# Loading the last token group of the first-layer input tile by tile, with earlier squaring and scaling of those tiles

A Trainium2 kernel in raw Bass, reviewed for correctness before it was run.

## The reference

~~~python
import functools
import jax, jax.numpy as jnp
from jax import lax
import numpy as np
D_MODEL = 1024
BATCH = 1
SEQ = 128
DEPTH = 2
DEC_BATCH = 1
DEC_SEQ = 1024
PAST_LEN = 256
GRID_W = 64
N_EVEN = (DEPTH + 1) // 2
N_ODD = DEPTH // 2
MOD_CHUNKS = 6
EPS = 1e-6
CONV_DIM = D_MODEL // 2
CONV_W = 3
N_Q_HEADS = 8
N_KV_HEADS = 2
GQA_GROUP = N_Q_HEADS // N_KV_HEADS
HEAD_DIM = (D_MODEL // 2) // N_Q_HEADS
WINDOW = 128
ATTN_BLOCK = 128
ROPE_BASE = 10000.0
AB_IN = 3 * CONV_DIM + (N_Q_HEADS + 2 * N_KV_HEADS) * HEAD_DIM
AB_OUT = CONV_DIM + N_Q_HEADS * HEAD_DIM
GLA_HEADS = 4
GLA_DK = (D_MODEL // 2) // GLA_HEADS
GLA_DV = D_MODEL // GLA_HEADS
GLA_RANK = 16
GLA_GATE_NORM = 16.0
GLA_CHUNK = 64
GLA_IN = 2 * GLA_HEADS * GLA_DK + 2 * GLA_HEADS * GLA_DV + 2 * GLA_RANK
D_FF = 4 * D_MODEL
NEG_INF = -1e30
kernel_name = 'hybrid_diffusion_conv_swa_gla_step'
def rms_norm(x, g):
    xf = x.astype(jnp.float32)
    y = xf * lax.rsqrt(jnp.mean(xf * xf, axis=-1, keepdims=True) + EPS)
    return (y * g.astype(jnp.float32)).astype(x.dtype)
def modulation(cond, w, b):
    m = jax.nn.silu(cond) @ w + b
    return [t[:, None, :] for t in jnp.split(m, MOD_CHUNKS, axis=-1)]
def sq_relu_mlp(h, w1, w2):
    return jnp.square(jax.nn.relu(h @ w1)) @ w2
def adaln_layer(x, cond, mod_w, mod_b, norm_g, w1, w2, mixer):
    sh1, sc1, gt1, sh2, sc2, gt2 = modulation(cond, mod_w, mod_b)
    h = rms_norm(x, norm_g[0]) * (1 + sc1) + sh1
    mix, aux = mixer(h)
    x = x + gt1 * rms_norm(mix, norm_g[1])
    h = rms_norm(x, norm_g[2]) * (1 + sc2) + sh2
    x = x + gt2 * rms_norm(sq_relu_mlp(h, w1, w2), norm_g[3])
    return x, aux
def short_conv(u, w):
    n = u.shape[1]
    pad = CONV_W // 2
    up = jnp.pad(u, ((0, 0), (pad, pad), (0, 0)))
    out = up[:, 0:n] * w[0]
    for i in range(1, CONV_W):
        out = out + up[:, i:i + n] * w[i]
    return out
def axial_rope(x):
    n = x.shape[1]
    rows = n // GRID_W
    pos_r = jnp.repeat(jnp.arange(rows), GRID_W)
    pos_c = jnp.tile(jnp.arange(GRID_W), rows)
    half = HEAD_DIM // 2
    quarter = half // 2
    inv = ROPE_BASE ** (-(jnp.arange(quarter, dtype=jnp.float32) * 2.0 / half))
    def rot(xa, pos):
        ang = pos.astype(jnp.float32)[:, None] * inv[None, :]
        cos = jnp.cos(ang)[None, :, None, :].astype(x.dtype)
        sin = jnp.sin(ang)[None, :, None, :].astype(x.dtype)
        x1, x2 = xa[..., :quarter], xa[..., quarter:]
        return jnp.concatenate([x1 * cos - x2 * sin, x2 * cos + x1 * sin], axis=-1)
    return jnp.concatenate([rot(x[..., :half], pos_r), rot(x[..., half:], pos_c)], axis=-1)
def sink_softmax(logits, sink):
    sb = jnp.broadcast_to(sink[:, :, None, None], logits.shape[:-1] + (1,))
    p = jax.nn.softmax(jnp.concatenate([logits, sb], axis=-1), axis=-1)
    return p[..., :-1]
def ctx_attention(q, k, v, sink):
    b, s = q.shape[:2]
    nb = s // ATTN_BLOCK
    scale = HEAD_DIM ** -0.5
    qb = q.reshape(b, nb, ATTN_BLOCK, N_KV_HEADS, GQA_GROUP, HEAD_DIM).swapaxes(0, 1)
    sink_f = sink.astype(jnp.float32).reshape(N_KV_HEADS, GQA_GROUP)
    def one_block(qblk):
        sc = jnp.einsum('bqhgd,bkhd->bhgqk', qblk, k, preferred_element_type=jnp.float32) * scale
        p = sink_softmax(sc, sink_f).astype(v.dtype)
        return jnp.einsum('bhgqk,bkhd->bqhgd', p, v)
    o = lax.map(one_block, qb)
    return o.swapaxes(0, 1).reshape(b, s, N_Q_HEADS * HEAD_DIM)
def latent_attention(q, k, v, k_ctx, v_ctx, sink):
    b, n = q.shape[:2]
    nb = n // ATTN_BLOCK
    scale = HEAD_DIM ** -0.5
    qb = q.reshape(b, nb, ATTN_BLOCK, N_KV_HEADS, GQA_GROUP, HEAD_DIM)
    def bands(t):
        tp = jnp.pad(t, ((0, 0), (ATTN_BLOCK, ATTN_BLOCK), (0, 0), (0, 0)))
        tp = tp.reshape(b, nb + 2, ATTN_BLOCK, N_KV_HEADS, HEAD_DIM)
        return jnp.concatenate([tp[:, :-2], tp[:, 1:-1], tp[:, 2:]], axis=2)
    kb, vb = bands(k), bands(v)
    blk = jnp.arange(nb)[:, None, None]
    qi = jnp.arange(ATTN_BLOCK)[None, :, None]
    kj = jnp.arange(3 * ATTN_BLOCK)[None, None, :]
    qpos = blk * ATTN_BLOCK + qi
    kpos = (blk - 1) * ATTN_BLOCK + kj
    valid = (jnp.abs(kpos - qpos) <= WINDOW) & (kpos >= 0) & (kpos < n)
    s_loc = jnp.einsum('bnqhgd,bnkhd->bnhgqk', qb, kb, preferred_element_type=jnp.float32) * scale
    s_loc = jnp.where(valid[None, :, None, None], s_loc, NEG_INF)
    s_ctx = jnp.einsum('bnqhgd,bphd->bnhgqp', qb, k_ctx, preferred_element_type=jnp.float32) * scale
    sink_f = sink.astype(jnp.float32).reshape(N_KV_HEADS, GQA_GROUP)
    p = sink_softmax(jnp.concatenate([s_loc, s_ctx], axis=-1), sink_f).astype(v.dtype)
    n_loc = 3 * ATTN_BLOCK
    o = (jnp.einsum('bnhgqk,bnkhd->bnqhgd', p[..., :n_loc], vb)
         + jnp.einsum('bnhgqp,bphd->bnqhgd', p[..., n_loc:], v_ctx))
    return o.reshape(b, n, N_Q_HEADS * HEAD_DIM)
def ab_split(h, w_in, conv_w):
    b, n, _ = h.shape
    z = h @ w_in
    c = CONV_DIM
    qd = N_Q_HEADS * HEAD_DIM
    kd = N_KV_HEADS * HEAD_DIM
    gate_b, gate_c, xin = z[..., :c], z[..., c:2 * c], z[..., 2 * c:3 * c]
    o = 3 * c
    q = z[..., o:o + qd].reshape(b, n, N_Q_HEADS, HEAD_DIM)
    k = z[..., o + qd:o + qd + kd].reshape(b, n, N_KV_HEADS, HEAD_DIM)
    v = z[..., o + qd + kd:].reshape(b, n, N_KV_HEADS, HEAD_DIM)
    conv_out = gate_b * short_conv(gate_c * xin, conv_w)
    return conv_out, q, k, v
def ab_context_mixer(h, w_in, conv_w, sink, w_out):
    conv_out, q, k, v = ab_split(h, w_in, conv_w)
    attn = ctx_attention(q, k, v, sink)
    return jnp.concatenate([conv_out, attn], axis=-1) @ w_out, (k, v)
def ab_latent_mixer(h, k_ctx, v_ctx, w_in, conv_w, sink, w_out):
    conv_out, q, k, v = ab_split(h, w_in, conv_w)
    attn = latent_attention(axial_rope(q), axial_rope(k), v, k_ctx.astype(v.dtype), v_ctx.astype(v.dtype), sink)
    return jnp.concatenate([conv_out, attn], axis=-1) @ w_out, None
def gla_split(h, w_in, gate_w, gate_b):
    b, n, _ = h.shape
    z = h @ w_in
    qk = GLA_HEADS * GLA_DK
    vd = GLA_HEADS * GLA_DV
    q = z[..., :qk]
    k = z[..., qk:2 * qk]
    v = z[..., 2 * qk:2 * qk + vd]
    og = z[..., 2 * qk + vd:2 * qk + 2 * vd]
    rf = z[..., 2 * qk + 2 * vd:2 * qk + 2 * vd + GLA_RANK]
    rb = z[..., 2 * qk + 2 * vd + GLA_RANK:]
    def heads(t, d):
        return t.reshape(b, n, GLA_HEADS, d).transpose(0, 2, 1, 3)
    def log_gate(r, i):
        return jax.nn.log_sigmoid((r @ gate_w[i] + gate_b[i]).astype(jnp.float32)) / GLA_GATE_NORM
    return (heads(q, GLA_DK) * GLA_DK ** -0.5, heads(k, GLA_DK), heads(v, GLA_DV), og,
            heads(log_gate(rf, 0), GLA_DK), heads(log_gate(rb, 1), GLA_DK))
def gla_chunk_scan(q, k, v, g, s0):
    b, hh, n, _ = q.shape
    nc = n // GLA_CHUNK
    def chunks(t):
        return t.astype(jnp.float32).reshape(b, hh, nc, GLA_CHUNK, t.shape[-1]).transpose(2, 0, 1, 3, 4)
    causal = jnp.tril(jnp.ones((GLA_CHUNK, GLA_CHUNK), dtype=bool))[:, :, None]
    def step(S, inp):
        qc, kc, vc, gc = inp
        bc = jnp.cumsum(gc, axis=2)
        o = jnp.einsum('bhcd,bhde->bhce', qc * jnp.exp(bc), S)
        diff = bc[:, :, :, None, :] - bc[:, :, None, :, :]
        decay = jnp.exp(jnp.where(causal, diff, -jnp.inf))
        att = jnp.einsum('bhid,bhijd->bhij', qc, decay * kc[:, :, None, :, :])
        o = o + jnp.einsum('bhij,bhje->bhie', att, vc)
        bl = bc[:, :, -1:, :]
        S = (jnp.exp(bl[:, :, 0, :])[..., None] * S
             + jnp.einsum('bhcd,bhce->bhde', kc * jnp.exp(bl - bc), vc))
        return S, o
    S, o = lax.scan(step, s0.astype(jnp.float32), (chunks(q), chunks(k), chunks(v), chunks(g)))
    return o.transpose(1, 2, 0, 3, 4).reshape(b, hh, n, GLA_DV), S
def gla_mixer(q, k, v, og, gf, gb, s0f, s0b, norm_g, w_out):
    b, _, n, _ = q.shape
    of, sf = gla_chunk_scan(q, k, v, gf, s0f)
    rev = lambda t: jnp.flip(t, axis=2)
    ob, sb = gla_chunk_scan(rev(q), rev(k), rev(v), rev(gb), s0b)
    o = (of + rev(ob)).transpose(0, 2, 1, 3)
    o = rms_norm(o, norm_g).reshape(b, n, GLA_HEADS * GLA_DV).astype(og.dtype) * jax.nn.silu(og)
    return o @ w_out, sf, sb
def gla_context_mixer(h, w_in, gate_w, gate_b, norm_g, w_out):
    q, k, v, og, gf, gb = gla_split(h, w_in, gate_w, gate_b)
    s0 = jnp.zeros((h.shape[0], GLA_HEADS, GLA_DK, GLA_DV), jnp.float32)
    out, sf, sb = gla_mixer(q, k, v, og, gf, gb, s0, s0, norm_g, w_out)
    return out, (sf, sb)
def gla_latent_mixer(h, s0f, s0b, w_in, gate_w, gate_b, norm_g, w_out):
    q, k, v, og, gf, gb = gla_split(h, w_in, gate_w, gate_b)
    out, _, _ = gla_mixer(q, k, v, og, gf, gb, s0f, s0b, norm_g, w_out)
    return out, None
def setup_inputs(seed: int = 0) -> dict:
    key = jax.random.key(seed)
    ks = jax.random.split(key, 24)
    f32 = jnp.float32
    def nrm(k, shape, s):
        return jax.random.normal(k, shape, f32) * s
    return {
        'x_prompt': nrm(ks[0], (BATCH, SEQ, D_MODEL), 1.0),
        'x_sample': nrm(ks[1], (DEC_BATCH, DEC_SEQ, D_MODEL), 1.0),
        'cache_k': nrm(ks[2], (DEC_BATCH, N_EVEN, PAST_LEN, N_KV_HEADS, HEAD_DIM), 1.0),
        'cache_v': nrm(ks[3], (DEC_BATCH, N_EVEN, PAST_LEN, N_KV_HEADS, HEAD_DIM), 1.0),
        'state_fwd': nrm(ks[4], (DEC_BATCH, N_ODD, GLA_HEADS, GLA_DK, GLA_DV), 0.5),
        'state_bwd': nrm(ks[5], (DEC_BATCH, N_ODD, GLA_HEADS, GLA_DK, GLA_DV), 0.5),
        'c': nrm(ks[6], (DEC_BATCH, D_MODEL), 1.0),
        'c_ctx': nrm(ks[7], (D_MODEL,), 1.0),
        'mod_w': nrm(ks[8], (DEPTH, D_MODEL, MOD_CHUNKS * D_MODEL), D_MODEL ** -0.5),
        'mod_b': nrm(ks[9], (DEPTH, MOD_CHUNKS * D_MODEL), 0.02),
        'norm_g': 1.0 + nrm(ks[10], (DEPTH, 4, D_MODEL), 0.05),
        'ab_w_in': nrm(ks[11], (N_EVEN, D_MODEL, AB_IN), D_MODEL ** -0.5),
        'conv_w': nrm(ks[12], (N_EVEN, CONV_W, CONV_DIM), CONV_W ** -0.5),
        'attn_sink': nrm(ks[13], (N_EVEN, N_Q_HEADS), 1.0),
        'ab_w_out': nrm(ks[14], (N_EVEN, AB_OUT, D_MODEL), AB_OUT ** -0.5),
        'gla_w_in': nrm(ks[15], (N_ODD, D_MODEL, GLA_IN), D_MODEL ** -0.5),
        'gla_gate_w': nrm(ks[16], (N_ODD, 2, GLA_RANK, GLA_HEADS * GLA_DK), GLA_RANK ** -0.5),
        'gla_gate_b': nrm(ks[17], (N_ODD, 2, GLA_HEADS * GLA_DK), 0.1),
        'gla_norm_g': 1.0 + nrm(ks[18], (N_ODD, GLA_DV), 0.05),
        'gla_w_out': nrm(ks[19], (N_ODD, GLA_HEADS * GLA_DV, D_MODEL), (GLA_HEADS * GLA_DV) ** -0.5),
        'mlp_w1': nrm(ks[20], (DEPTH, D_MODEL, D_FF), D_MODEL ** -0.5),
        'mlp_w2': nrm(ks[21], (DEPTH, D_FF, D_MODEL), D_FF ** -0.5),
    }
def reference(x_prompt, x_sample, cache_k, cache_v, state_fwd, state_bwd, c, c_ctx,
              mod_w, mod_b, norm_g, ab_w_in, conv_w, attn_sink, ab_w_out,
              gla_w_in, gla_gate_w, gla_gate_b, gla_norm_g, gla_w_out, mlp_w1, mlp_w2):
    x = x_prompt
    cond_ctx = c_ctx[None, :]
    ks, vs, sfs, sbs = [], [], [], []
    for l in range(DEPTH):
        j = l // 2
        if l % 2 == 0:
            mixer = functools.partial(ab_context_mixer, w_in=ab_w_in[j], conv_w=conv_w[j],
                                      sink=attn_sink[j], w_out=ab_w_out[j])
        else:
            mixer = functools.partial(gla_context_mixer, w_in=gla_w_in[j], gate_w=gla_gate_w[j],
                                      gate_b=gla_gate_b[j], norm_g=gla_norm_g[j], w_out=gla_w_out[j])
        x, aux = adaln_layer(x, cond_ctx, mod_w[l], mod_b[l], norm_g[l], mlp_w1[l], mlp_w2[l], mixer)
        if l % 2 == 0:
            ks.append(aux[0])
            vs.append(aux[1])
        else:
            sfs.append(aux[0])
            sbs.append(aux[1])
    y_prompt = x
    new_cache_k = jnp.stack(ks, axis=1)
    new_cache_v = jnp.stack(vs, axis=1)
    new_state_fwd = jnp.stack(sfs, axis=1)
    new_state_bwd = jnp.stack(sbs, axis=1)
    x = x_sample
    for l in range(DEPTH):
        j = l // 2
        if l % 2 == 0:
            mixer = functools.partial(ab_latent_mixer, k_ctx=cache_k[:, j], v_ctx=cache_v[:, j],
                                      w_in=ab_w_in[j], conv_w=conv_w[j], sink=attn_sink[j], w_out=ab_w_out[j])
        else:
            mixer = functools.partial(gla_latent_mixer, s0f=state_fwd[:, j], s0b=state_bwd[:, j],
                                      w_in=gla_w_in[j], gate_w=gla_gate_w[j], gate_b=gla_gate_b[j],
                                      norm_g=gla_norm_g[j], w_out=gla_w_out[j])
        x, _ = adaln_layer(x, c, mod_w[l], mod_b[l], norm_g[l], mlp_w1[l], mlp_w2[l], mixer)
    y_sample = x
    return (y_prompt, y_sample, new_cache_k, new_cache_v, new_state_fwd, new_state_bwd)
_drawn_inputs = setup_inputs
def setup_inputs(seed=0):
    import zlib
    import numpy as np
    out = dict(_drawn_inputs(seed))
    spreads = {}
    factors = {'cache_k': 3.552,
     'cache_v': 3.131,
     'state_fwd': 25.86,
     'state_bwd': 29.274,
     'attn_sink': 8.0,
     'gla_norm_g': 8.595}
    for name, (base, spread) in spreads.items():
        noise = np.random.default_rng([zlib.crc32(name.encode()), seed]).standard_normal(out[name].shape)
        drawn = base * np.exp(spread * noise) if base else spread * noise
        out[name] = __import__('jax').numpy.asarray(drawn.astype(out[name].dtype))
    for name, factor in factors.items():
        out[name] = (out[name] * factor).astype(out[name].dtype)
    return out
~~~

## The kernel before

This version passed the check below.

Parts that the change does not touch are left out, as marked.

~~~python
from contextlib import ExitStack, contextmanager
import numpy as np
import concourse.bass as bass
from concourse import mybir
ALU = mybir.AluOpType
ACT = mybir.ActivationFunctionType
F32 = mybir.dt.float32
F32R = mybir.dt.float32r
U8 = mybir.dt.uint8
AX_X = mybir.AxisListType.X
P = 128
D = 1024
DC = D // P
TILES = 9
TOK = TILES * P
GROUPS = 3
GT = TILES // GROUPS
GN = GT * P
LAT = TOK - P
EPS = 1e-6
KINDS = 6
CONV = D // 2
CC = CONV // P
HD = 64
PAST = 256
FF = 4 * D
NF = FF // P
AB_IN = 2304
GH = 4
DV = 256
RANK = 16
ZR = 2 * RANK
GLA_IN = 3104
GATE_NORM = 16.0
LEVELS = [64, 32, 16, 8, 4, 2, 1]
SLOTS = 4
UNIT_BANKS = 2
MODS = 5
MOD_ROWS = 32
PARTS = 6
PIECES_HELD = 2 * SLOTS
PRODUCTS = 7
JOBS = FF // (2 * P)
BAND = 1e30
# ... lines 45 to 70 left out
def build(nc, io):
    base = 16512
    Q = TILES * D * 4
    RA, RB, RC, RD = (base + i * Q for i in range(4))
    RW = base + 4 * Q
    PANEL = D * 4
    RS = RW + 3 * SLOTS * PANEL
    RK = RS + 9248
    def at(name, shape, dt, offset):
        return nc.alloc_sbuf_tensor_at(name, shape, dt, offset=offset)
    x_in = at("x_in", [P, TILES, D], F32, RB)
    mod_w = [[at(f"mod_w{x}{i}", [P, 2, CONV], F32, (RA, RC)[i // 4] + 18432 * x + 4096 * (i % 4)) for i in range(DC)]
             for x in range(2)]
# ... lines 84 to 128 left out
    HG = DC * GN * 4
    TAIL = 2 * HG
# ... lines 131 to 141 left out
    HALF = 6144
# ... lines 143 to 218 left out
    with ExitStack() as ctx:
        ps = ctx.enter_context(nc.psum_tensor("ps", [P, 8, 512], F32))
        psf = ps[:, :, :].rearrange("p b n -> p (b n)")
        def sem(name):
            return ctx.enter_context(nc.semaphore(name))
        const_in = sem("const_in")
        landed = [sem(f"landed{i}") for i in range(DC + MODS)]
        mod_landed = landed[0:DC]
        modp_landed = landed[DC:DC + MODS]
        hid_out, HID_BASE = landed[0:4], 32
# ... lines 229 to 245 left out
        kc_read = sem("kc_read")
        first_in = [sem(f"first_in{i}") for i in range(GROUPS)]
        mod_rows = sem("mod_rows")
        dve_set = sem("dve_set")
# ... lines 250 to 330 left out
        diag_ready = sem("diag_ready")
        khn_t = sem("khn_t")
        khn_ready = sem("khn_ready")
        ob_ready = sem("ob_ready")
        ob_taken = sem("ob_taken")
        upd_ready = sem("upd_ready")
        st_ready = sem("st_ready")
        st_in = sem("st_in")
        stf_in = sem("stf_in")
        st_out = sem("st_out")
        o_ready = sem("o_ready")
        o_sum = sem("o_sum")
        o_sq = sem("o_sq")
        o_rcp = sem("o_rcp")
        o_gate = sem("o_gate")
        o_nrm = sem("o_nrm")
        ot_ready = sem("ot_ready")
        gm_hi = sem("gm_hi")
        gm_lo = sem("gm_lo")
        dec_ready = sem("dec_ready")
        gla_free = sem("gla_free")
        y_scaled = sem("y_scaled")
        pool_sum = sem("pool_sum")
        ek_ready = sem("ek_ready")
        k0_ready = sem("k0_ready")
        block = ctx.enter_context(nc.Block())
        N_CONST = 6
        O_BANK, TURN_BANK, ROWS_BANK, ROPE_BANK, KC_BANK = 3, 3, 2, 7, 5
        ROUNDS = 2 * KINDS - 2
        LATE = ROUNDS * DC
        IN_PANELS = 2 + 4 + 3 * CC
        UNITS = IN_PANELS * GROUPS
        CONV_UNIT = 6 * GROUPS
        PAIRS = 4 * TILES
        FIRST_USED = 2 * DC
        FRONT = ([(g, c) for half in range(2) for g in range(2) for c in range(CC * half, CC * (half + 1))]
                 + [(2, c) for c in range(DC)])
        second_landed = [(first_in[0], 32), (first_in[1], 16), (cond_in, 48), (const_in, 16 * N_CONST)]
        second_landed += [(mod_landed[b], 16) for b in range(DC - len(second_landed))]
        TURN_RING = (5, 6, 7, 3)
        RING = len(TURN_RING)
        TURN_MODS, COND_BANK = 4, 4
        PIECES = 2 * GROUPS
        MIXED = [(g, part) for g in range(GROUPS) for part in (1, 0)]
        MIX_CHUNKS = tuple(range(CC, DC)) + tuple(range(CC))
        OUT_SLOTS = ((0, 1, 2), (3, 0, 1), (2, 0, 1))
        OUT_ORDER = ((0, 1, 2), (1, 2, 0), (1, 2, 0))
        OUT_USES = [sum(s.count(i) for s in OUT_SLOTS) for i in range(GT + 1)]
        TURNS = [0] + list(range(TILES - 1, 0, -1))
        NL = len(LEVELS)
        WIDE = 2
        FINE = NL - WIDE
        def updates_done(n):
            return n if n < TILES else TILES - 1 + 2 * (n - TILES + 1)
        def own_tiles(b):
            return [0] if b == 0 else [x for x in (b - 1, b, b + 1) if 1 <= x < TILES]
        def pair_of_unit(u):
            return u - CONV_UNIT if u >= CONV_UNIT else None
        def pair_width(p):
            b = p // 4
            return (len(own_tiles(b)) + (2 if b else 0)) * P
        def s_bank(u):
            return psf[:, (4 + 2 * u) * 512:(6 + 2 * u) * 512]
        def weights(p):
            return (prob_0, prT_0) if p < 4 else (prob, prT)
        def wide(x):
            return x[:, :, :].rearrange("p t n -> p (t n)")
        mod_unit = [u for u in range(2, CONV_UNIT) for _ in range(2)]
        for s in range(UNITS - CONV_UNIT):
            late_burst = s // 3 % 3 == 2
            last = s >= UNITS - CONV_UNIT - 3
            mod_unit += [CONV_UNIT + s] * ((2, 2, 0) if last else (0, 2, 2) if late_burst else (2, 1, 1))[s % 3]
        assert len(mod_unit) == LATE
        def mods_after(u):
            return [k for k in range(LATE) if mod_unit[k] == u]
# ... lines 406 to 430 left out
        TURNED = ((1, (0,), (1,)), (1, (2,), (3,)), (1, (4,), (5, 6)), (1, (7,), ()), (2, (), (0, 1)), (2, (2,), (3, 4)),
                  (2, (5,), (6,)), (2, (7,), ()))
        Z_FIRST = 12
# ... lines 434 to 438 left out
        OP_PANELS = GROUPS * DC
        FEEDS_TO_GLA = IN_PANELS + OP_PANELS + 2 * NF + 7 * JOBS // 2 + 9 + 2 * OP_PANELS
        FEEDS_TO_PAIRS = [IN_PANELS + OP_PANELS + 2 * NF, FEEDS_TO_GLA + OP_PANELS + 2 * NF]
        PASSES = (0, JOBS, 2 * JOBS, 5 * JOBS // 2, 3 * JOBS)
        HELD = 7 * JOBS // 2
        MLP_USES = 6
        ACC_AFTER_GLA_IN = OUT_USES[GT - 1] + MLP_USES + 2 * GROUPS
# ... lines 446 to 452 left out
        POSTS = {(0, 3): 0, (3, 3): 1, (5, 3): 2}
# ... lines 454 to 459 left out
        SECOND = tuple(c + CC * k for c in range(CC) for k in range(2))
# ... lines 461 to 488 left out
        def _(sp):
            T = Tally()
# ... lines 491 to 496 left out
            def feed(pieces, slot=None):
# ... lines 498 to 501 left out
                sp.sem_inc(sp_gate, 1)
                for lo, up, c0, c1, src in pieces:
                    landed_in[s] += 16
                    dst = p_raw[s][lo:up, c0:c1] if c1 == DC else p_raw[s][lo:up, :, c0:c1]
                    sp.dma_start(dst, src).then_inc(pan_in[s], 16)
            def out_rows(layer, c):
                if layer:
                    src = io["gla_w_out"][0][P * c:P * (c + 1), :]
                elif c < CC:
                    src = io["ab_w_out"][0][P * c:P * (c + 1), :]
                else:
                    for u in range(2):
                        r = CONV + 4 * HD * u + HD * (c - CC)
                        yield HD * u, HD * (u + 1), 0, DC, io["ab_w_out"][0][r:r + HD, :].rearrange("p (c n) -> p c n", n=P)
                    return
                yield 0, P, 0, DC, src.rearrange("p (c n) -> p c n", n=P)
            def columns(w, f):
                return w.rearrange("(k p) (f n) -> f p k n", p=P, n=P)[f]
            def in_panel(p):
                w_in = io["ab_w_in"][0]
                if p < 2:
                    feed([(0, P, 0, DC, columns(w_in[:, 4 * CONV:4 * CONV + 2 * P], p))], p % 3)
                elif p < 6:
                    qw = w_in[:, 3 * CONV:4 * CONV].rearrange("(k p) (u j n) -> u j p k n", p=P, u=2, n=HD)
                    feed([(0, P, HD * u, HD * (u + 1), qw[u, p - 2]) for u in range(2)], p % 3)
                else:
                    i, part = divmod(p - 6, 3)
                    part = (1, 2, 0)[part]
                    feed([(0, P, 0, DC, columns(w_in[:, part * CONV:(part + 1) * CONV], i))], p % 3)
            def late_mod(k):
                if k >= MODS:
                    sp.wait_ge(modp_used, FIRST_USED + k - MODS + 1)
                layer, kind = divmod(k // DC + 2, KINDS)
                b = k % DC
                src = io["mod_w"][layer][P * b:P * (b + 1), kind * D:(kind + 1) * D]
                sp.dma_start(mod_p[k % MODS][:], src).then_inc(modp_landed[k % MODS], 16)
            def first_mod(half, b):
                src = io["mod_w"][0][P * b:P * (b + 1), 0:2 * D].rearrange("p (a h n) -> p a h n", a=2, h=2)
                if half:
                    sp.wait_ge(*second_landed[b])
                    sp.dma_start(mod_w[1][b][:], src[:, :, 1, :]).then_inc(second_landed[b][0], 16)
                else:
                    sp.dma_start(mod_w[0][b][:], src[:, :, 0, :]).then_inc(mod_landed[b], 16)
            def first_x(n):
                if n == 0:
                    sp.dma_start(x_in[:, 0, :], io["x_prompt"][0]).then_inc(first_in[0], 16)
                    sp.dma_start(x_in[:, 1:3, :], io["x_sample"][0, 0:2 * P].rearrange("(t p) d -> p t d", p=P)).then_inc(
                        first_in[0], 16)
                else:
                    sp.dma_start(x_in[:, 3 * n:3 * n + 3, :], io["x_sample"][0, GN * n - P:GN * (n + 1) - P].rearrange(
                        "(t p) d -> p t d", p=P)).then_inc(first_in[n], 16)
            first_x(0)
            first_x(1)
            for b in range(DC):
                first_mod(0, b)
            in_panel(0)
            for b in range(DC):
                first_mod(1, b)
            first_x(2)
            in_panel(1)
            for k in range(MODS):
                late_mod(k)
            for dst, src in ((cosT[:], io["c_cos"]), (sinT[:], io["c_sin"]), (rot[:], io["c_rot"])):
                sp.dma_start(dst, src).then_inc(rope_in, 16)
            for dst, src in ((kc_n[:], io["cache_k"][0, 0].rearrange("(t p) h d -> p t (h d)", p=P)),
                             (v_c[:], io["cache_v"][0, 0].rearrange("(t p) h d -> p t (h d)", p=P)),
                             (band[:, 0, :], io["c_band"][:, 0, :]), (band[:, 2, :], io["c_band"][:, 1, :])):
                sp.dma_start(dst, src).then_inc(att_in, 16)
            for u in range(UNITS):
                if u % GROUPS == 0 and u // GROUPS + 2 < IN_PANELS:
                    in_panel(u // GROUPS + 2)
                for k in mods_after(u):
                    if k + MODS < LATE:
                        late_mod(k + MODS)
            for p in range(3):
                feed(out_rows(0, out_chunk(0, p)))
            sp.wait_ge(modp_used, FIRST_USED + LATE)
            sp.sem_inc(pan_used, 1)
            feed(out_rows(0, out_chunk(0, 3)))
            def load_x(layer, n):
                if layer == 0:
                    if n == 0:
                        sp.dma_start(xt[0][:, 0, :], io["x_prompt"][0]).then_inc(x_loaded[0], 16)
                        sp.dma_start(xt[0][:, 1:3, :], io["x_sample"][0, 0:2 * P].rearrange("(t p) d -> p t d", p=P)).then_inc(
                            x_loaded[0], 16)
                    else:
                        sp.dma_start(xt[0][:, 3 * n:3 * n + 3, :], io["x_sample"][0, GN * n - P:GN * (n + 1) - P].rearrange(
                            "(t p) d -> p t d", p=P)).then_inc(x_loaded[n], 16)
                else:
# ... lines 591 to 600 left out
            def mlp_panels(layer):
# ... lines 602 to 636 left out
                def rows_in(n):
# ... lines 638 to 641 left out
                    if kind == 0:
                        sp.dma_start(p_raw[s][:], w2[2 * j]).then_inc(pan_in[s], 16)
                    elif kind == 1:
                        sp.dma_start(p_raw[s][:, CC:DC], w2[2 * j + 1][:, CC:DC]).then_inc(pan_in[s], 16)
                    else:
# ... lines 647 to 732 left out
        FACTORS = len(factor_at)
# ... lines 734 to 755 left out
        E_BANK = (2, 7)
# ... lines 757 to 795 left out
        def _(pool):
            T = Tally()
# ... lines 798 to 824 left out
        @block.scalar
        def _(act):
            T = Tally()
            def small(dst, src):
                act.dma_start(dst, src).then_inc(const_in, 16)
            small(rows1[0:96, :], io["mod_b"].rearrange("l (r n) -> (l r) n", n=P))
            small(rows2[0:64, :], io["norm_g"].rearrange("l i (r n) -> (l i r) n", n=P))
            small(rows2[64:72, :], io["gla_gate_b"].rearrange("a d (r n) -> (a d r) n", n=P))
            small(rows2[72:74, :], io["gla_norm_g"].rearrange("a (r n) -> (a r) n", n=P))
            small(rows2[74:86, :], io["conv_w"].rearrange("a w (r n) -> (a w r) n", n=P))
            small(sink[:], io["attn_sink"].partition_broadcast(P).rearrange("p a h -> p (a h)"))
            def own(ins):
                ins.then_inc(act_own, 1)
                act.wait_ge(act_own, T.next(act_own))
            act.wait_ge(dve_set, 3)
            act.wait_ge(cond_turned, 1)
            nc.scalar.activation(csil[:, :, 0:2], ps[:, COND_BANK, 0:16].rearrange("p (c k) -> p k c", c=2),
                                 ACT.Silu).then_inc(csil_ready, 1)
            turned = [0]
            def turn_take(bank, g, layer, kind, c, hi=None):
                act.wait_ge(tr_done, T.next(tr_done))
                n = turned[0]
                turned[0] += 1
                if n >= 2:
                    act.wait_ge(h_ready, n - 1)
                for out in ([h32[n % 2][:]] if hi is None else [h32[n % 2][:], hi]):
                    for lo, up, cond in conds(g):
                        last = nc.scalar.activation(out[:, lo * P:up * P], ps[:, bank, lo * P:up * P], ACT.Identity,
                                                    bias=mods[:, layer, kind, c, cond:cond + 1],
                                                    scale=mods[:, layer, kind + 1, c, cond:cond + 1])
                last.then_inc(tr_read, 1)
            def panel_split_hi(s, pieces=1, width=P):
                act.wait_ge(pan_in[s], T.next(pan_in[s], 16 * pieces))
                nc.scalar.activation(p_hi[s][:, :, 0:width], p_raw[s][:, :, 0:width], ACT.Copy).then_inc(pan_hi, 1)
            def first_square(g, tiles=range(GT)):
                for t in tiles:
                    i = GT * g + t
                    if t == 0:
                        act.wait_ge(first_in[g], 32 if g == 0 else 16)
                    own(nc.scalar.activation(junk_n[:], x_in[:, i, :], ACT.Square, scale=1.0 / 32,
                                             accum_out=st_n[:, 1, 3, 0, i:i + 1]))
                    nc.scalar.activation(st_n[:, 1, 3, 1, i:i + 1], st_n[:, 1, 3, 0, i:i + 1], ACT.Sqrt,
                                         bias=eps[:, 0:1]).then_inc(pre_root, 1)
            def late_rows(q):
                act.wait_ge(modp_used, FIRST_USED + DC * (q + 1))
                if q:
                    act.wait_ge(mod_turned, 2 + q)
                nc.scalar.activation(mod_r[:], ps[:, ROWS_BANK, 0:256], ACT.Copy).then_inc(mod_rows, 1)
            def unit_take(u):
                p, n = divmod(u, GROUPS)
                b = u % UNIT_BANKS
                cols = slice(GN * n, GN * (n + 1))
                src = ps[:, b, 0:GN]
                act.wait_ge(unit_done, u + 1)
                if p < 6:
                    dst = k_t[:, cols] if p == 0 else v_t[:, cols] if p == 1 else q_t[:, p - 2, cols]
                    nc.scalar.activation(dst, src, ACT.Copy, scale=1.0 if p < 2 else HD ** -0.5).then_inc(unit_read, 1)
                    return
                i, part = divmod(p - 6, 3)
                if part == 1:
                    if i:
                        act.wait_ge(conv_y, i)
                    else:
                        act.wait_ge(u_clear, 1)
                    if n == 0:
                        nc.scalar.activation(u_cv[:, 1:P + 1], ps[:, b, 0:P], ACT.Copy)
                        nc.scalar.activation(u_cv[:, P + 3:GN + 3], ps[:, b, P:GN], ACT.Copy).then_inc(unit_read, 1)
                    else:
                        nc.scalar.activation(u_cv[:, GN * n + 3:GN * (n + 1) + 3], src, ACT.Copy).then_inc(unit_read, 1)
                    return
                if part == 2:
                    act.wait_ge(conv_u, GROUPS * i + n + 1)
                elif i:
                    act.wait_ge(conv_m, GROUPS * (i - 1) + n + 1)
                nc.scalar.activation(c_cv[:, cols], src, ACT.Copy).then_inc(unit_read, 1)
            def mod_sums(half):
                act.wait_ge(modp_used, DC * (half + 1))
                cols = slice(256 * half, 256 * (half + 1))
                nc.scalar.activation(mod_a[:, cols], ps[:, ROWS_BANK, cols], ACT.Copy).then_inc(mod_rows, 1)
            def first_take(n):
                g, c = FRONT[n]
                turn_take(TURN_RING[n % RING], g, 0, 0, c, h0[g][0][:, c, :] if act_makes_hi(g, c) else None)
            first_square(0)
            first_square(1)
            mod_sums(0)
            panel_split_hi(0)
            act.wait_ge(mods_ready, 1)
            for n in range(DC):
                first_take(n)
            mod_sums(1)
            act.wait_ge(mods_ready, 2)
            for n in range(DC, 2 * DC):
                first_take(n)
                if DC < n < DC + 4:
                    first_square(2, (n - DC - 1,))
            panel_split_hi(1)
            unit_take(0)
            for n in range(2 * DC, 3 * DC):
                first_take(n)
                if n == 2 * DC + RING - 1:
                    unit_take(1)
            def exps(p):
                x = smx[:, p % 2]
                out, n = weights(p)[0], pair_width(p)
                for u in range(2):
                    act.wait_ge(s_max, 2 * p + u + 1)
                    nc.scalar.activation(wide(out[u])[:, 0:n], s_bank(u)[:, 0:n], ACT.Exp, bias=x[:, 1, u:u + 1],
                                         accum_out=x[:, 2, u:u + 1])
                    head = p % 4 + 4 * u
                    nc.scalar.activation(x[:, 3, u:u + 1], sink[:, head:head + 1], ACT.Exp,
                                         bias=x[:, 1, u:u + 1]).then_inc(s_exp, 1)
            def turned_weights(p):
                n = pair_width(p)
                for u in range(2):
                    act.wait_ge(pt_ready, 2 * p + u + 1)
                    last = nc.scalar.activation(wide(weights(p)[1][u])[:, 0:n], s_bank(u)[:, 0:n], ACT.Copy)
                last.then_inc(pt_a, 1)
            def output_take(p):
                b, j = divmod(p, 4)
                act.wait_ge(pv_ready, p + 1)
                nc.scalar.activation(q_t[:, j, b * P:(b + 1) * P], ps[:, O_BANK, 2 * P:3 * P], ACT.Copy).then_inc(ao_taken, 1)
            def mixed_hi(i):
                g, part = MIXED[i]
                cols = slice(GN * g, GN * (g + 1))
                if part == 0:
                    act.wait_ge(conv_m, GROUPS * (CC - 1) + g + 1)
                    act.wait_ge(cache_out, 32)
                    nc.scalar.activation(conv_hi[:, :, cols], conv_f[:, :, cols], ACT.Copy).then_inc(mix_hi, 1)
                else:
                    if g:
                        act.wait_ge(ao_taken, PAIRS)
                    nc.scalar.activation(at_hi[g][:], q_t[:, :, cols], ACT.Copy).then_inc(mix_hi, 1)
# ... lines 957 to 1004 left out
            def pre_square(layer, part, g):
                for t in range(GT):
                    i = 3 * g + t
                    if part:
                        act.wait_ge(x_new, T.next(x_new))
                    elif t == 0:
                        act.wait_ge(x_new, T.next(x_new, GT))
                    own(nc.scalar.activation(junk_n[:], xt[layer][:, i, :], ACT.Square, scale=1.0 / 32,
# ... lines 1013 to 1132 left out
            def pairs(layer):
# ... lines 1134 to 1139 left out
                for j in range(JOBS):
                    for step in range(PRODUCTS):
# ... lines 1142 to 1151 left out
                        if j + 1 < JOBS:
                            round_piece(layer, j + 1, step)
                        elif step in (4, 6):
                            round_held(layer, step // 2 - 2)
                        if (j, step) == (0, 5):
# ... lines 1157 to 1301 left out
            def exp_factor(kind, tile, level=0):
# ... lines 1303 to 1309 left out
                if kind in ("k1", "q0"):
                    nc.scalar.activation(out, (bc_b if kind == "k1" else bc_f)[:, tile], ACT.Exp, scale=s).then_inc(e_ready, 1)
                elif kind == "q1":
                    r = gap_at[(kind, tile, 0)]
                    act.wait_ge(d_ready, r + 1)
# ... lines 1315 to 1426 left out
        def _(dve):
            T = Tally()
            V = nc.vector
# ... lines 1430 to 1437 left out
            def split_lo(s, width=P):
                dve.wait_ge(pan_hi, T.next(pan_hi))
                V.tensor_tensor(p_lo[s][:, :, 0:width], p_raw[s][:, :, 0:width], p_hi[s][:, :, 0:width].bitcast(F32),
                                ALU.subtract).then_inc(pan_lo, 1)
            def first_scale(g, tiles=range(GT)):
                for t in tiles:
                    i = GT * g + t
                    r = st_n[:, 1, 3, 2, i:i + 1]
                    dve.wait_ge(pre_root, T.next(pre_root))
                    own(V.reciprocal(r, st_n[:, 1, 3, 1, i:i + 1]))
                    V.tensor_scalar(x_in[:, i, :], x_in[:, i, :], r, None, ALU.mult).then_inc(xn_ready, 1)
            turned = [0]
            def turn_split(h, c, hi_made=False):
                n = turned[0]
                turned[0] += 1
                dve.wait_ge(tr_read, T.next(tr_read))
                if not hi_made:
                    own(V.tensor_scalar(h[0][:, c, :], h32[n % 2][:], 1.0, None, ALU.mult))
                V.tensor_tensor(h[1][:, c, :], h32[n % 2][:], h[0][:, c, :].bitcast(F32), ALU.subtract).then_inc(h_ready, 1)
            first_scale(0)
            first_scale(1)
            dve.wait_ge(vec_turned, 1)
            V.tensor_copy(vec1[:, 0:96], ps[:, 7, 0:96]).then_inc(vec_copied, 1)
            V.tensor_copy(vec2[:, 0:86], ps[:, 7, P:P + 86]).then_inc(vec_copied, 1)
            dve.wait_ge(vec_copied, 2)
            for layer in range(2):
                bias = vec1[:, 48 * layer:48 * (layer + 1)].rearrange("p (a c) -> p a c", c=DC).unsqueeze(3)
                last = V.tensor_copy(mods[:, layer], bias.broadcast_to([P, KINDS, DC, 2]))
            own(last)
            def weigh(layer, kind, norm, plus, c0=0, c1=DC):
                g = vec2[:, 32 * layer + 8 * norm + c0:32 * layer + 8 * norm + c1].unsqueeze(2).broadcast_to([P, c1 - c0, 2])
                x = mods[:, layer, kind, c0:c1]
                return V.scalar_tensor_tensor(out=x, in0=x, scalar=plus, in1=g, op0=ALU.add, op1=ALU.mult)
            def first_add(half):
                dve.wait_ge(mod_turned, half + 1)
                for kind in range(2):
                    m = mods[:, 0, kind, CC * half:CC * (half + 1)].rearrange("p (j i) k -> p j i k", i=2)
                    x = ps[:, TURN_MODS, 256 * half:256 * (half + 1)].rearrange("p (i j r) -> p j i r", i=2, j=4)
                    last = V.tensor_tensor(m, x[:, 2 * kind:2 * kind + 2, :, 0:2], m, ALU.add)
                own(last)
                weigh(0, 1, 0, 1.0, CC * half, CC * (half + 1)).then_inc(mods_ready, 1)
            def first_split(n):
                g, c = FRONT[n]
                turn_split(h0[g], c, act_makes_hi(g, c))
            first_add(0)
            split_lo(0)
            for n in range(DC):
                first_split(n)
            first_add(1)
            for n in range(DC, 3 * DC):
                first_split(n)
                if DC + 1 < n < DC + 5:
                    first_scale(2, (n - DC - 2,))
                if n == 2 * DC - 1:
                    split_lo(1)
            dve.wait_ge(h_ready, GROUPS * DC)
            V.memset(u_cv[:], 0.0).then_inc(u_clear, 1)
            dve.wait_ge(u_clear, 1)
            def late_add(q):
                dve.wait_ge(mod_turned, q + 3)
                x = ps[:, TURN_BANK, 0:256].rearrange("p (i j r) -> p j i r", i=2, j=4)[:, :, :, 0:2]
                layer, kind = divmod(q + 2, KINDS)
                m = mods[:, layer, kind].rearrange("p (j i) k -> p j i k", i=2)
                V.tensor_tensor(m, x, m, ALU.add).then_inc(mod_added, 1)
            def rope(r):
                x, cols = rope_piece(r)
                if r == 0:
                    dve.wait_ge(rope_in, 48)
                dve.wait_ge(rope_mm, r + 1)
                V.tensor_tensor(rt2[:], ps[:, ROPE_BANK, :], sinT[:, cols], ALU.mult).then_inc(rope_read, 1)
                own(V.tensor_tensor(x, x, cosT[:, cols], ALU.mult))
                dve.wait_ge(rope_read, r + 1)
                V.tensor_tensor(x, x, rt2[:], ALU.add).then_inc(rope_done, 1)
                dve.wait_ge(rope_done, r + 1)
            def conv(u):
                i, part, n = (u - CONV_UNIT) // 9, (u - CONV_UNIT) // 3 % 3, u % GROUPS
                cols = slice(GN * n, GN * (n + 1))
                w = [vec2[:, 74 + CC * a + i:75 + CC * a + i] for a in range(3)]
                if part == 1:
                    for v in (u, u - GROUPS):
                        dve.wait_ge(*reads(v))
                    for d0, s0, m in ([(1, 0, P), (P + 3, P, GN - P)] if n == 0 else [(GN * n + 3, GN * n, GN)]):
                        last = V.tensor_tensor(u_cv[:, d0:d0 + m], u_cv[:, d0:d0 + m], c_cv[:, s0:s0 + m], ALU.mult)
                    last.then_inc(conv_u, 1)
                    if n == 2:
                        dve.wait_ge(conv_u, GROUPS * (i + 1))
                        own(V.tensor_scalar(y_cv[:], u_cv[:, 0:1154], w[0], None, ALU.mult))
                        own(V.scalar_tensor_tensor(out=y_cv[:], in0=u_cv[:, 1:1155], scalar=w[1], in1=y_cv[:],
                                                   op0=ALU.mult, op1=ALU.add))
                        V.scalar_tensor_tensor(out=y_cv[:], in0=u_cv[:, 2:1156], scalar=w[2], in1=y_cv[:],
# ... lines 1528 to 1727 left out
            def sum_weights(layer, j, i):
# ... lines 1729 to 1734 left out
                if i == 0:
                    dve.wait_ge(w_in[j % 2], W_BASE + 16 * (JOBS // 2 * layer + j // 2 + 1))
                elif i == 1:
                    dve.wait_ge(w_summed, n + 1)
                out, x, y, op = ((w_sum[0][:], w_block(j, 1, 0), w_block(j, 1, 1), ALU.add),
# ... lines 1740 to 1804 left out
            LEFT, RIGHT = slice(0, D // 2), slice(D // 2, D)
            def pass_read(layer, kind, t):
# ... lines 1807 to 1809 left out
                if kind == 1:
                    last = V.tensor_tensor(xn[:, t, :], pp[layer][:, t, :], x, ALU.add)
                elif kind == 2:
                    last = V.tensor_tensor(xn[:, t, LEFT], xn[:, t, LEFT], x[:, RIGHT], ALU.add)
                elif kind == 3:
                    V.tensor_tensor(xn[:, t, LEFT], xn[:, t, LEFT], x[:, LEFT], ALU.add)
                    last = V.tensor_tensor(xn[:, t, RIGHT], u_sum[:, t, :], x[:, LEFT], ALU.add)
# ... lines 1817 to 1824 left out
            def pairs(layer):
# ... lines 1826 to 1834 left out
                for j in range(JOBS):
                    for step in range(PRODUCTS):
# ... lines 1837 to 1847 left out
                        if j + 1 < JOBS:
# ... lines 1849 to 1853 left out
                            split_piece(layer, j + 1, step)
                        elif step in (3, 5):
                            sum_held(layer, step // 2 - 1)
                            split_rows(layer, step // 2 - 1)
# ... lines 1858 to 1976 left out
            def scale(kind, tile, level=0):
# ... lines 1978 to 1980 left out
                if kind in ("S", "M"):
# ... lines 1982 to 1985 left out
                    out, x = xx[level % 2][0 if kind == "S" else 1][:], (gk if kind == "S" else gq)[:, tile]
                elif kind == "k1":
                    if a:
                        dve.wait_ge(khn_t, a)
                    out, x = kh[:], gk[:, tile]
                elif kind == "q1":
                    if a > 1:
                        dve.wait_ge(ob_ready, a)
# ... lines 1994 to 2021 left out
            for a, tile in enumerate(TURNS):
                for level in range(NL):
# ... lines 2024 to 2026 left out
                    if level > WIDE:
                        place(a, level - 1)
                    elif level == 0 and a:
                        place(a - 1, NL - 1)
                    if level == 1 and a:
# ... lines 2032 to 2113 left out
        def _(pe):
            T = Tally()
            M = nc.tensor
# ... lines 2117 to 2122 left out
            def first_turn(g, c):
# ... lines 2124 to 2129 left out
                for t in range(GT):
                    last = turn(ps[:, b, t * P:(t + 1) * P], x_in[:, GT * g + t, c * P:(c + 1) * P])
                last.then_inc(tr_done, 1)
            late = [0]
# ... lines 2134 to 2228 left out
            def first_mod(half, b):
# ... lines 2230 to 2232 left out
                else:
                    pe.wait_ge(mod_landed[b], 16)
                for j in range(4):
                    last = M.matmul(ps[32 * j:32 * j + MOD_ROWS, ROWS_BANK, 256 * half:256 * (half + 1)], csil[:, b, :],
# ... lines 2237 to 2266 left out
            for u in range(UNITS):
# ... lines 2268 to 2270 left out
                if pair:
                    unit(u, lambda c: output(pair - 1) if c == 3 else None)
                elif u >= GROUPS:
                    unit(u)
                if u == 2:
# ... lines 2276 to 2410 left out
            def pair_products(layer, j):
                n = JOBS * layer + j
                before = JOBS * layer + j - 2
                for step in range(PRODUCTS):
                    pe.wait_ge(piece_lo, PRODUCTS * n + step + 1)
                    which = (0, 1, 2, 1, 0, 1, 2)[step]
                    if step < 3:
                        if j == 0:
                            pe.wait_ge(*((up_read[0], T.last(up_read[0]) + 1), (up_read[1], T.last(up_read[1]) + 1),
                                         (acc_read[0], acc_uses[0]))[which])
                        elif j == 1:
                            pe.wait_ge(*((acc_read[0], acc_uses[0]), (acc_read[1], acc_uses[1]), (acc_read[1], acc_uses[1]))[which])
                        else:
                            pe.wait_ge(*((c_relu, 4 * before + 1), (c_summed, 5 * before + 4), (c_summed, 5 * before + 5))[which])
                    elif step == 4:
                        pe.wait_ge(p1_copied, n + 1)
                    else:
# ... lines 2428 to 2609 left out
            def gram(a, i, stationary, moving):
                if i == 0 and a:
                    pe.wait_ge(gram_taken, FINE * a - 1)
                elif i == 3 and a:
                    pe.wait_ge(gram_taken, FINE * a)
                elif i == 4:
                    pe.wait_ge(diag_ready, a + 1)
                elif i > 4:
                    pe.wait_ge(gram_taken, FINE * a + i - 2 - WIDE)
                for h in range(GH):
                    x, y = stationary[:, h, :], moving[:, h, :]
                    if i == 0:
                        out = ps[:, 0, h * P:(h + 1) * P]
                        M.matmul(out, x, y, start=True, stop=False)
                        last = M.matmul(out, x, y, start=False, stop=True)
                    elif i <= WIDE:
                        n = LEVELS[i - 1]
                        for b in range(P // n):
# ... lines 2628 to 2737 left out
_INS = ["x_prompt", "x_sample", "cache_k", "cache_v", "state_fwd", "state_bwd", "c", "c_ctx", "mod_w", "mod_b", "norm_g",
        "ab_w_in", "conv_w", "attn_sink", "ab_w_out", "gla_w_in", "gla_gate_w", "gla_gate_b", "gla_norm_g", "gla_w_out",
        "mlp_w1", "mlp_w2"]
_OUTS = [("y_prompt", (1, P, D)), ("y_sample", (1, LAT, D)), ("new_cache_k", (1, 1, P, 2, HD)),
         ("new_cache_v", (1, 1, P, 2, HD)), ("new_state_fwd", (1, 1, GH, P, DV)), ("new_state_bwd", (1, 1, GH, P, DV))]
def kernel(**inputs):
# ... lines 2744 to 2748 left out
    io = {name: nc.dram_tensor(name, a.shape, mybir.dt.from_np(a.dtype), kind="ExternalInput").ap()
          for name, a in arrays.items()}
    for name, shape in _OUTS:
        io[name] = nc.dram_tensor(name, shape, F32, kind="ExternalOutput").ap()
    for name in ("x_scratch", "og_scratch"):
        io[name] = nc.dram_tensor(name, (TILES, P, D), F32, kind="Internal").ap()
    io["hid_scratch"] = nc.dram_tensor("hid_scratch", (JOBS, PRODUCTS, P, GN), F32, kind="Internal").ap()
# ... lines 2756 to 2759 left out
~~~

## The change

The last three tiles of `x_in` used to arrive as one DMA, so the squaring of the first of them waited for all three. The change issues one DMA per tile, each counted on its own entry of `last_in`, reusing semaphores from earlier loads so that no new ones are needed. ScalarE then squares tile 6 right after `mod_sums(1)` and tiles 7 and 8 between turned chunks. VectorE scales each tile one step later, so the front end overlaps better with the loads.

~~~diff
--- before.py
+++ after.py
@@ -364,8 +364,9 @@
         PAIRS = 4 * TILES
         FIRST_USED = 2 * DC
         FRONT = ([(g, c) for half in range(2) for g in range(2) for c in range(CC * half, CC * (half + 1))]
                  + [(2, c) for c in range(DC)])
+        last_in = [(first_in[2], 0), (mod_landed[0], 16), (mod_landed[1], 16)]
         second_landed = [(first_in[0], 32), (first_in[1], 16), (cond_in, 48), (const_in, 16 * N_CONST)]
         second_landed += [(mod_landed[b], 16) for b in range(DC - len(second_landed))]
         TURN_RING = (5, 6, 7, 3)
         RING = len(TURN_RING)
@@ -546,11 +547,17 @@
                 if n == 0:
                     sp.dma_start(x_in[:, 0, :], io["x_prompt"][0]).then_inc(first_in[0], 16)
                     sp.dma_start(x_in[:, 1:3, :], io["x_sample"][0, 0:2 * P].rearrange("(t p) d -> p t d", p=P)).then_inc(
                         first_in[0], 16)
+                elif n == 1:
+                    sp.dma_start(x_in[:, 3:6, :], io["x_sample"][0, 2 * P:5 * P].rearrange("(t p) d -> p t d", p=P)).then_inc(
+                        first_in[1], 16)
                 else:
-                    sp.dma_start(x_in[:, 3 * n:3 * n + 3, :], io["x_sample"][0, GN * n - P:GN * (n + 1) - P].rearrange(
-                        "(t p) d -> p t d", p=P)).then_inc(first_in[n], 16)
+                    for t in range(GT):
+                        if t:
+                            sp.wait_ge(*last_in[t])
+                        src = io["x_sample"][0, (GT * n - 1 + t) * P:(GT * n + t) * P]
+                        sp.dma_start(x_in[:, GT * n + t, :], src).then_inc(last_in[t][0], 16)
             first_x(0)
             first_x(1)
             for b in range(DC):
                 first_mod(0, b)
@@ -858,9 +865,11 @@
                 nc.scalar.activation(p_hi[s][:, :, 0:width], p_raw[s][:, :, 0:width], ACT.Copy).then_inc(pan_hi, 1)
             def first_square(g, tiles=range(GT)):
                 for t in tiles:
                     i = GT * g + t
-                    if t == 0:
+                    if g == 2:
+                        act.wait_ge(last_in[t][0], last_in[t][1] + 16)
+                    elif t == 0:
                         act.wait_ge(first_in[g], 32 if g == 0 else 16)
                     own(nc.scalar.activation(junk_n[:], x_in[:, i, :], ACT.Square, scale=1.0 / 32,
                                              accum_out=st_n[:, 1, 3, 0, i:i + 1]))
                     nc.scalar.activation(st_n[:, 1, 3, 1, i:i + 1], st_n[:, 1, 3, 0, i:i + 1], ACT.Sqrt,
@@ -911,13 +920,14 @@
             act.wait_ge(mods_ready, 1)
             for n in range(DC):
                 first_take(n)
             mod_sums(1)
+            first_square(2, (0,))
             act.wait_ge(mods_ready, 2)
             for n in range(DC, 2 * DC):
                 first_take(n)
-                if DC < n < DC + 4:
-                    first_square(2, (n - DC - 1,))
+                if n in (DC + 1, DC + 3):
+                    first_square(2, ((n - DC + 1) // 2,))
             panel_split_hi(1)
             unit_take(0)
             for n in range(2 * DC, 3 * DC):
                 first_take(n)
@@ -1485,10 +1495,10 @@
                 first_split(n)
             first_add(1)
             for n in range(DC, 3 * DC):
                 first_split(n)
-                if DC + 1 < n < DC + 5:
-                    first_scale(2, (n - DC - 2,))
+                if n in (DC, DC + 2, DC + 4):
+                    first_scale(2, ((n - DC) // 2,))
                 if n == 2 * DC - 1:
                     split_lo(1)
             dve.wait_ge(h_ready, GROUPS * DC)
             V.memset(u_cv[:], 0.0).then_inc(u_clear, 1)
~~~

## The check

The check is the build for the chip, then a run in the instruction-level simulator with its race detector on. The run must end, and the outputs must be finite and agree with the reference within bounds. The ways it can end:

A. it passes
B. a data race: two accesses to the same memory (SBUF, PSUM or DRAM) that nothing orders, a PSUM bank conflict among them
C. a semaphore race: a wait that different increments can meet, or an increment or clear that is not ordered with a wait and can change what the wait sees
D. deadlock or hang: instructions wait on each other for ever, whether the build finds the cycle, the simulator stops, or the run times out
E. NaN or inf turns up in an output or on the way
F. wrong values: finite, but they differ from the reference by more than the check allows
G. a read of memory that was never written or still holds another tile's data, or an access out of bounds
H. the build refuses the kernel: no space, an operand or instruction that the hardware rules do not allow, or a check of the builder such as low-precision accumulation
I. the chip stops the program with an error

## The review, before the run

**Semaphores of the three new DMAs (highest risk).** `last_in = [(first_in[2], 0), (mod_landed[0], 16), (mod_landed[1], 16)]` assumes that `mod_landed[0]` and `mod_landed[1]` stand at 16 when the x tiles are issued. Their increments, in SP order, are as follows.

- `first_mod(0, b)` adds 16 to `mod_landed[b]` for b = 0..7.
- `first_mod(1, b)` adds 16 to `second_landed[b][0]`. The list starts with four entries, so `range(DC - len(second_landed))` is `range(4)`, and b = 4..7 use `mod_landed[0..3]`, each with base 16. `mod_w[1][4]` therefore takes `mod_landed[0]` from 16 to 32, and `mod_w[1][5]` does the same for `mod_landed[1]`.
- `first_x(2)` runs after that loop. For t = 1, `sp.wait_ge(*last_in[t])` asks `mod_landed[0]` for only 16, which `first_mod(0, 0)` already gave. The DMA of tile 7 is issued while the load of `mod_w[1][4]` may still be in flight. Tile 8 and `mod_w[1][5]` have the same relation on `mod_landed[1]`.

Each of these semaphores now has two unordered DMAs, both starting from a base of 16, and ends at 48.

ScalarE waits `act.wait_ge(last_in[t][0], last_in[t][1] + 16)`, which is 32. Either the modulation weights or the x tile can supply the second 16. If the weights land first, as issue order suggests, `first_square(2, (1,))` may read `x_in[:, 7, :]` before it has landed.

The TensorE wait for half 1 is in elided lines. By the convention of `second_landed` it should be base + 16 = 32 for b = 4, and it becomes equally ambiguous: tile 7 could release the matmul on `mod_w[1][4]`.

Being issued from one queue does not help. The Trainium skill's page "DMA: Bandwidth & Descriptors" says that completion is not FIFO per issuing engine. It also says that two in-flight DMAs on one semaphore can fill each other's count. The existing `sp.wait_ge(*second_landed[b])` before each reuse shows the discipline needed. The new wait would have to be for 32, with the consumer at 48.

**Later use of the same semaphores.** `hid_out, HID_BASE = landed[0:4], 32` relies on all four ending at 32. `landed[0]` and `landed[1]` now end at 48, so waits counted from `HID_BASE` would be satisfied 16 early. `HID_BASE` is not in the diff. This is a second fault of the same kind, but much later in the run.

**Tile 6.** `first_in[2]` has base 0, one DMA and a wait for 16. This is safe.

**Shapes and addresses.** For n = 1, rows `2 * P:5 * P` equal the old `GN - P:2 * GN - P`, that is 256:640. For n = 2, tile t takes rows (5 + t)·128, so 640 to 1024, into `x_in` slots 6, 7 and 8. The layouts match the old rearrange.

**Instruction order and deadlock.** ScalarE squares tile 6 before `mods_ready` 2, tile 7 after `first_take(9)` and tile 8 after `first_take(11)`. VectorE scales them after `first_split(8)`, `(10)` and `(12)`.

- `first_take(12)` needs `h_ready` 11, which comes from split 10, before the scale of tile 7.
- `first_take(13)` needs split 11. Each `pre_root` is produced before the VectorE step that waits for it.
- Tile 6's DMA depends on SP waits for earlier loads and on the `pan_used` wait of `feed` in `in_panel(0)`, all unchanged from the version that passed, so there is no cycle. The new SP waits for 16 are already satisfied.

**Counts.** `pre_root` and `xn_ready` each still get three increments for group 2, in tile order. `range(DC, 3 * DC)` reaches n = 8, 10 and 12 once each.

**Buffers.** `x_in` lies in RB and `mod_w` in RA and RC, so the new DMAs overlap no modulation weights. `junk_n` and `st_n` are used as before under `own`.

**Numerics and build.** The arithmetic is unchanged, and the new DMAs are plain contiguous row copies.

**Least trusted place.** The base values 16 for `mod_landed[0]` and `mod_landed[1]` in `last_in`. The race detector should object to a wait for 32 that two different DMAs can meet. An unordered read of `x_in[:, 7, :]` is the same fault seen from the memory side.

A 4%, B 12%, C 78%, D 1%, E 1%, F 1%, G 2%, H 0.5%, I 0.5%.

Forecast: C

## The result

The version failed with a semaphore race.

~~~text
SemaphoreRace: PE (I-13738) waits for semaphore $101 landed0 >= 32, which can be met by SP (I-397) (incremented it to 32) and also by SP (I-406) (incremented it to 48): on hardware the wait may pass after either.
~~~

## The repair

A later version passed the same check. Against the failing version:

~~~diff
--- before.py
+++ after.py
@@ -359,19 +359,19 @@
         ROUNDS = 2 * KINDS - 2
         LATE = ROUNDS * DC
         IN_PANELS = 2 + 4 + 3 * CC
         UNITS = IN_PANELS * GROUPS
         CONV_UNIT = 6 * GROUPS
         PAIRS = 4 * TILES
         FIRST_USED = 2 * DC
         FRONT = ([(g, c) for half in range(2) for g in range(2) for c in range(CC * half, CC * (half + 1))]
                  + [(2, c) for c in range(DC)])
-        last_in = [(first_in[2], 0), (mod_landed[0], 16), (mod_landed[1], 16)]
+        last_in = [(first_in[2], 0), (first_in[0], 48), (first_in[1], 32)]
         second_landed = [(first_in[0], 32), (first_in[1], 16), (cond_in, 48), (const_in, 16 * N_CONST)]
         second_landed += [(mod_landed[b], 16) for b in range(DC - len(second_landed))]
         TURN_RING = (5, 6, 7, 3)
         RING = len(TURN_RING)
         TURN_MODS, COND_BANK = 4, 4
         PIECES = 2 * GROUPS
         MIXED = [(g, part) for g in range(GROUPS) for part in (1, 0)]
         MIX_CHUNKS = tuple(range(CC, DC)) + tuple(range(CC))
         OUT_SLOTS = ((0, 1, 2), (3, 0, 1), (2, 0, 1))
~~~

## Why

**The fault.** It lies in the base values of `last_in = [(first_in[2], 0), (mod_landed[0], 16), (mod_landed[1], 16)]`. The 16 is the count after the first load on each semaphore, but each already has a second.

Loads on `mod_landed[0]`, which is `landed[0]`, in SP's code order:

- `first_mod(0, 0)` adds 16, giving 16.
- `first_mod(1, 4)` waits for 16 and adds 16, giving 32. `second_landed` has four explicit entries, so `(mod_landed[b], 16) for b in range(4)` serves b = 4 to 7.
- The new tile loop, at t = 1, waits only for 16 and adds 16, giving 48.

The wait for 16 is met by the first load alone, so the tile's DMA can be in flight together with that of `mod_w[1][4]`. Either can carry the count to 32.

The tool names `PE (I-13738)` waiting for `landed0 >= 32`, with increments by `SP (I-397)` and `SP (I-406)`. Suppose numbers run consecutively with one per wait and per DMA, and 397 is the load of `mod_w[1][4]`. The wait and load pairs for b = 5, 6, 7 end at 403. The first tile's DMA is 404, the new wait 405, and the second tile's DMA 406. This fits the message.

The half-1 branch of PE's `first_mod` is left out above. A wait for 32 before using `mod_w[1][4]` is inferred from `second_landed`.

By the same arithmetic ScalarE's `act.wait_ge(last_in[t][0], last_in[t][1] + 16)`, also 32, is ambiguous. `mod_landed[1]` has the same pattern with `mod_w[1][5]` and t = 2. The run stopped at one report and shows neither.

**The repair.** One line changes: the last two entries become `(first_in[0], 48)` and `(first_in[1], 32)`.

- `first_in[0]` gets 32 from the two DMAs of `first_x(0)` and 16 from `mod_w[1][0]`, so 48. SP waits for 48 before issuing the tile, which brings it to 64, and ScalarE waits for 64.
- `first_in[1]` gets 16 from `first_x(1)` and 16 from `mod_w[1][1]`, so 32. SP waits for 32, the tile brings it to 48, and ScalarE waits for 48.

Every earlier load on the semaphore has landed before the tile's DMA is issued, so the base and the tile's level each have one source. This is a cure, since the data is ordered as well as the count. The move also leaves `landed[0]` and `landed[1]` at 32 after this phase, the value in `hid_out, HID_BASE = landed[0:4], 32`.

The per-tile split, the moved `first_square` and `first_scale` calls and the explicit `n == 1` branch are kept in the passing version, so they are not in themselves the fault.

**Not settled.** The failing run does not show whether the counts of 48 would also have upset the later `hid_out` waits, because it stopped at one report.

## On a chip

Yes, it could do harm: TensorE could use `mod_w[1][4]`, or ScalarE square a tile of `x_in`, before all of it has landed, giving wrong values in some runs. This rests on the Trainium skill's page "DMA: Bandwidth & Descriptors", which reports stale reads on trn2 when two DMAs in flight shared one semaphore; this kernel was not run on a chip above.

## The review in hindsight

The review's forecast and main cause were right. The deciding step was adding up every increment of `mod_landed[0]` in SP order, including the ones that reach it through `second_landed`, and seeing that `sp.wait_ge(*last_in[t])` asks for 16 where 32 is already on its way. It led with ScalarE's wait for 32 and then derived that TensorE's wait on the half-1 weights becomes "equally ambiguous"; the tool reported the TensorE one.

Its sketch of a cure, "The new wait would have to be for 32, with the consumer at 48", would give each level one source, but leaves `landed[0]` and `landed[1]` at 48 against a `HID_BASE` of 32. The review raised that conflict in its next paragraph without joining the two. The repair avoids it by moving to `first_in[0]` and `first_in[1]`.

## What to carry to other kernels

When a DMA is put on a semaphore already in use, list every increment on it in issue order, including those reached through helper lists or aliases, and, if any wait counts only the earlier ones, order the new DMA behind their full sum, for example by making the issuer wait for it. A wait for an earlier partial sum can leave two DMAs in flight on one count, and issue order on one queue does not decide which completes first. Check also that later phases which start from a fixed base on that semaphore still find that base.
